# A change to a kernel

A Trainium2 kernel in raw Bass. Each change is traced through the code before it is run; then its result is given, and at the end why.

## The inputs

From the reference program:

~~~python
D_MODEL = 1024
BATCH = 1
SEQ = 512
DEPTH = 2
GRID_W = 64
CTX_LEN = 256
N_EVEN = (DEPTH + 1) // 2
N_ODD = DEPTH // 2
EPS = 1e-6
ROPE_THETA = 10000.0
CONV_K = 5
Q_BLOCK = 128
DN_HEADS = 8
DN_DK = 128
DN_DV = 128
DN_CHUNK = 64
SSD_HEADS = 16
SSD_HEAD_DIM = 64
SSD_GROUPS = 2
SSD_STATE = 128
SSD_CHUNK = 128
SSD_INNER = SSD_HEADS * SSD_HEAD_DIM
DA_HEADS = 8
DA_DIM = 64
MLA_HEADS = 8
MLA_Q_RANK = 512
MLA_KV_RANK = 256
MLA_NOPE = 128
MLA_ROPE = 64
MLA_V = 128
FFN_HIDDEN = ((8 * D_MODEL + 3 * 256 - 1) // (3 * 256)) * 256
DN_QK = DN_HEADS * DN_DK
DN_VW = DN_HEADS * DN_DV
SSD_BC = SSD_GROUPS * SSD_STATE
EV_CONV = 2 * DN_QK + DN_VW + SSD_INNER + 2 * SSD_BC
EV_GATE = DN_VW + SSD_INNER
EV_SMALL = 4 * DN_HEADS + 2 * SSD_HEADS
EV_IN = EV_CONV + EV_GATE + EV_SMALL
EV_CONV_SPLITS = [DN_QK, 2 * DN_QK, 2 * DN_QK + DN_VW, 2 * DN_QK + DN_VW + SSD_INNER, 2 * DN_QK + DN_VW + SSD_INNER + SSD_BC]
EV_MIX = DN_VW + SSD_INNER
DA_QK = DA_HEADS * 2 * DA_DIM
~~~

The reference program's inputs, by name, type and shape:

~~~text
x: float32 [1, 512, 1024]
c: float32 [1, 1024]
ctx: float32 [1, 256, 1024]
c_ctx: float32 [1024]
ada_w: float32 [2, 1024, 6144]
ada_b: float32 [2, 6144]
norm_mix: float32 [2, 1024]
norm_ffn: float32 [2, 1024]
ffn_w_in: float32 [2, 1024, 5632]
ffn_w_out: float32 [2, 2816, 1024]
ev_w_in: float32 [1, 1024, 6720]
ev_conv_w: float32 [1, 5, 4608]
ev_conv_b: float32 [1, 4608]
dn_a_log: float32 [1, 2, 8]
dn_dt_bias: float32 [1, 2, 8]
dn_norm: float32 [1, 128]
ssd_a_log: float32 [1, 2, 16]
ssd_dt_bias: float32 [1, 2, 16]
ssd_d: float32 [1, 16]
ssd_norm: float32 [1, 1024]
ev_w_out: float32 [1, 2048, 1024]
od_w_in: float32 [1, 1024, 3904]
da_q_norm: float32 [1, 64]
da_k_norm: float32 [1, 64]
da_lambda: float32 [1, 4, 64]
da_sub_norm: float32 [1, 128]
mla_q_a_norm: float32 [1, 512]
mla_w_uq: float32 [1, 512, 1536]
mla_kv_a_norm: float32 [1, 256]
mla_w_ukv: float32 [1, 256, 2048]
mla_q_norm: float32 [1, 192]
mla_k_norm: float32 [1, 192]
od_w_out: float32 [1, 2048, 1024]
~~~

## The kernel

This version passes the check below. Parts that the changes do not touch are left out, as marked.

~~~python
import math
from contextlib import ExitStack
import numpy as np
import concourse.bass as bass
from concourse import mybir
P = 128
D = 1024
KD = D // P
LAT = 512
CTX = 256
T = LAT + CTX
NT = T // P
# ... lines 13 to 120 left out
SQUARED = {r: [(k, (0, 1)) for k in range(WHOLE[r])] + [(k, (x,)) for x in range(2) for k in range(WHOLE[r], KD)] for r in (1, 2, 3)}
SQUARED0 = {r: sum(len(SQUARED[x]) for x in range(1, r)) for r in (1, 2, 3)}
ADDED = {r: [(k, parts) for k, parts in SQUARED[r] if 0 < k < KD - 1] for r in (1, 2, 3)}
# ... lines 124 to 130 stand in the diff
          "ss_su": ("rec_su", 20), "ss_ssum": ("dn_ss", 2), "sd_turn": ("dn_x6", 12), "sd_bc": ("dn_y5", 12), "sd_tok": ("dn_kv", 24),
          "sd_gf": ("dn_gg", 10), "sd_e": ("dn_e", 12), "sd_rhs": ("dn_rhs", 24), "sd_rha": ("dn_sq", 4),
          "ss_sq": ("dn_orec", 12), "ss_ln": ("dn_oln", 12), "ss_root": ("dn_og", 12), "sd_high": ("dn_y6", 12),
          "sd_low": ("dn_ot", 12), "sd_cb": ("dn_at", 36), "sd_gm": ("dn_ke", 12), "sd_m": ("rec_acc", 12),
          "sd_yi": ("rec_sd", 16), "ss_t": ("rec_t", 20), "ss_acc": ("rec_o", 24), "ss_s": ("rec_s", 20),
# ... lines 136 to 143 stand in the diff
    v = np.zeros((P, SMALL), np.float32)
    def put(col, src):
        src = np.asarray(src).reshape(-1, P)
        v[:, col:col + src.shape[0]] = src.T
# ... lines 148 to 161 left out
    for col, src in ((V_DAQ, a["da_q_norm"]), (V_DAK, a["da_k_norm"]),
                     (V_MQR, a["mla_q_norm"][:, P:P + 64]), (V_MKR, a["mla_k_norm"][:, P:P + 64])):
# ... lines 164 to 176 left out
    S = schedule()
# ... lines 178 to 211 left out
def ada_blocks(w):
# ... lines 213 to 217 left out
    rows = np.asarray(w).transpose(0, 2, 1).reshape(48, 2, P, D).transpose(0, 2, 1, 3)
# ... lines 219 to 221 left out
def build(nc, a, out, scr):
    f32, f32r = mybir.dt.float32, mybir.dt.float32r
    ALU, ACT, AX = mybir.AluOpType, mybir.ActivationFunctionType, mybir.AxisListType
    ds = bass.ds
    S = schedule()
    whole = ExitStack()
    table = {}
    def sig(name):
        name = SHARED[name][0] if name in SHARED else name
        if name not in table:
            table[name] = whole.enter_context(nc.semaphore(name))
        return table[name]
    def past(name):
        return SHARED[name][1] if name in SHARED else 0
    def tile(stack, name, shape, dt=f32):
        return stack.enter_context(nc.sbuf_tensor(name, [P] + shape, dt))
    with whole:
# ... lines 239 to 256 left out
        ps = whole.enter_context(nc.psum_tensor("ps", [P, 8, 512], f32))
# ... lines 258 to 271 left out
        with ExitStack() as st:
# ... lines 273 to 290 left out
            with ExitStack() as s2:
                Gh, Gl = tile(s2, "Gh", [8, T], f32r), tile(s2, "Gl", [8, T], f32r)
                sgb = [tile(s2, f"sgb{j}", [T]) for j in range(2)]
                hdb = [tile(s2, f"hdb{j}", [T]) for j in range(2)]
                adl = tile(s2, "adl", [2, D])
# ... lines 296 to 302 stand in the diff
        with ExitStack() as st:
            tile(st, "mixed", [96 * 256])
            with ExitStack() as s2:
                mst = [tile(s2, f"mst{j}", [T]) for j in range(4)]
# ... lines 307 to 356 left out
        def place(name, kb, shape, dt=f32):
            with ExitStack() as st:
                if kb:
                    tile(st, f"{name}_at", [256 * kb])
                return tile(st, name, shape, dt)
# ... lines 362 to 371 left out
        cbd = place("cbd", 14, [P + NT * 32])
        cbf, dte = cbd[:, 0:P], cbd[:, P:P + NT * 32].rearrange("p (t n) -> p t n", t=NT)
        grows, heads_of = place("grows", 32, [T], f32r), place("heads_of", 72, [32 * 64], f32r)
        MhL, MhC = place("MhL", 32, [16, LAT], f32r), place("MhC", 80, [16, CTX], f32r)
        MlL, MlC = place("MlL", 64, [8, LAT], f32r), place("MlC", 96, [8, CTX], f32r)
# ... lines 377 to 392 stand in the diff
            for e in ("pe", "act", "dve", "pool"):
                eng.wait_ge(sig(f"{e}_phase"), k)
        def phase_end(eng, name, n=1):
            eng.drain().then_inc(sig(f"{name}_phase"), n)
        def loop(eng, n, body, first=0):
# ... lines 398 to 401 left out
        class Link:
            def __init__(self, eng, name, start=0):
                self.eng, self.sem, self.n = eng, sig(name), start
            def __call__(self, ins):
                self.n = self.n + 1
                ins.then_inc(self.sem, 1)
                self.eng.wait_ge(self.sem, self.n)
        def wide(t, k=KD, w=256):
            return t[:, 0:k * w].rearrange("p (k n) -> p k n", k=k)
        def load_slab(sp, n, i):
            w = width(n, i)
            sp.wait_ge(sig("slab_lo"), 2 * i + n + 1)
            for x in range(2):
                h = slice(x * w // 2, (x + 1) * w // 2)
                src = a["slabs"][n + 2 * i, :, h] if type(i) is int else \
                    a["slabs"][ds(2 * i + n, 1), :, h].rearrange("a p n -> p (a n)")
                sp.dma_start(raw[n % 2][:, h], src).then_inc(sig(f"slab_in{n % 2}"), 16)
# ... lines 419 to 425 left out
        def hi_slab(act, n, i, before=None):
# ... lines 427 to 430 left out
            nc.scalar.activation(Wh[n % 2][:, 0:w], raw[n % 2][:, 0:w], ACT.Copy).then_inc(sig("slab_hi"), 1)
# ... lines 432 to 436 left out
        scr_p = scr["chunks"].rearrange("m p t -> p m t")
        vscr = scr["values"]
        mix_p = scr["mix"].rearrange("m p t -> p m t")
        def product(pe, pair, use, lhs, rhs, k, w, m=P, order=None, ready=None, cols=None, done="gemm_done", span=None):
            if use is not None:
                pe.wait_ge(sig(f"gemm_evac{pair}"), use + 1)
            for s, c in enumerate(order or range(k)):
# ... lines 444 to 447 left out
                for b, at, t0, t1 in cols or ((0, 0, 0, min(w, 512)), (1, 0, 512, w)):
# ... lines 449 to 453 left out
                    last = nc.tensor.matmul(o, lhs(c)[1], rhs(c, t0, t1)[0], start=False, stop=(s == k - 1))
# ... lines 455 to 459 left out
        def pe_wide(pe, name, k, hh, hl, w, ready=None, r=None):
# ... lines 461 to 539 left out
        def pe_fo_split(pe):
            n0, ns, u0, c0 = S["fo02"]
            first, n = sum(GROUPS[:2]), GROUPS[2]
            def chunk(k, j, **more):
# ... lines 544 to 550 left out
                at = (k % 2) * P
# ... lines 552 to 654 left out
            nc.tensor.matmul(ps[:, 5, 384:386], ones, lam[:, 6:8], start=True, stop=True).then_inc(sig("lam_sum"), 1)
# ... lines 656 to 833 left out
        def unit(slot, d, last=NT - 1, first=0):
# ... lines 835 to 841 left out
        def scol(j, c, d, g, h0=0, n=8):
            at = 16 + 16 * d + 8 * g + h0
            return gcol[:, j, c, at:at + n]
        def pe_ssd(pe):
# ... lines 846 to 874 left out
            def within(n):
# ... lines 876 to 880 left out
                for h in range(8):
                    half = slice(64 * (h % 2), 64 * (h % 2) + 64)
# ... lines 883 to 885 left out
            def read(slot, d):
# ... lines 887 to 893 left out
                if n:
                    name, count = read_free(slot, d)
# ... lines 896 to 899 left out
            def spread(slot, d):
# ... lines 901 to 910 left out
                for j in range(4):
                    at = 16 * g + 8 * d + 2 * j
# ... lines 913 to 970 left out
        UNITS = []
        for first, n, w, span, gain, r in ((0, 8, LAT, 64, V_DAQ, 0), (8, 8, T, 64, V_DAK, 1), (36, 1, T, 64, V_MKR, 3),
                                           (16, 8, LAT, P, V_MQN, None), (24, 4, LAT, 64, V_MQR, 2), (28, 8, T, P, V_MKN, None)):
            for m in range(n):
                UNITS.append((first + m, w, span, gain, r, sum(x[4] is not None for x in UNITS)))
        QKV = []
# ... lines 977 to 985 left out
        STORED = [x for x in QKV if x[3] != "latent"]
        ROOTS = [x for x in QKV if x[3] == "unit" or x[3] == "latent" and x[4] in (3, 5)]
        def chunk_width(x):
            return UNITS[x[4]][1] if x[3] == "unit" else T if x[3] == "rows" or x[4] >= 4 else LAT
        def latent(t, k):
            at = LAT * min(k, 4) + T * max(k - 4, 0)
# ... lines 992 to 1029 left out
        def pe_sums(pe, x):
# ... lines 1031 to 1036 left out
            first, last = (True, True) if kind == "unit" else (m in (0, 4), m in (3, 5))
# ... lines 1038 to 1045 left out
            ins.then_inc(sig("un_ss" if kind == "unit" else "la_ss"), 1)
        def pe_qkv1(pe):
            pe.wait_ge(sig("ada_taken"), ADA_ROWED + 64)
            for q, x in enumerate(QKV):
                name, n, cc = x[0:3]
                if name == "uq1" and x[4] == 17:
                    pe.wait_ge(sig("la_lo"), 6)
                    pe.wait_ge(sig("la_hi"), 6)
# ... lines 1054 to 1058 left out
        for hh in range(2):
# ... lines 1060 to 1065 left out
        def group_first(n):
            return 28 * (n // 12) + sum(len(groups_of(m)) for m in range(n % 12))
        def pe_attention(pe):
# ... lines 1069 to 1105 stand in the diff
                if j == 0:
                    pe.wait_ge(sig("at_p"), past("at_p") + 12 * i + n + 1)
                pe.wait_ge(sig("at_pt"), past("at_pt") + 28 * i + g + 1)
                for s_, (b, kt) in enumerate(groups_of(n)[j]):
                    ins = nc.tensor.transpose(ps[:, 6, s_ * P:(s_ + 1) * P], prb[n % 3][:, b, kt * P:(kt + 1) * P], ident)
                ins.then_inc(sig("at_tr"), 1)
            def output(i, n, j):
                g, groups = group_first(n) + j, groups_of(n)
                kind, hh, x = ITEMS[n % 12]
                if j == 0:
                    pe.wait_ge(sig("at_o"), past("at_o") + 12 * i + n + 1)
# ... lines 1117 to 1123 stand in the diff
                                           pT[g % 4][:, y * w // P:(y + 1) * w // P, :], start=(kt == 0), stop=(kt == NT - 1))
                if j == len(groups) - 1:
                    ins.then_inc(sig("at_pv"), 1)
            def turn(i, first, last):
# ... lines 1128 to 1143 left out
            pe.wait_ge(sig("un_sin"), 21)
# ... lines 1145 to 1212 left out
        def act_high(act, r, w, layer, part, k):
            act.wait_ge(sig("mod_done"), 8 * r + k + 1)
            c = 48 * layer + 8 * part + k
            x, dst = mdl[k % 4], mdl[k % 4] if k % 2 else Hh[:, k, :]
# ... lines 1217 to 1224 left out
        def act_square(act, r, j):
            k, parts = SQUARED[r][j]
            t0, t1 = HALVES[r][parts[0]][0], HALVES[r][parts[-1]][1]
            dst = nrs if k == 0 else nsl
            if 0 < k < KD - 1:
                y = ADDED0[r] + ADDED[r].index((k, parts))
                dst = nsq[y % 2]
# ... lines 1232 to 1240 left out
        def act_part_high(act, r, x, k):
            layer, part, _ = NORM_OF[r]
            hh, (t0, t1) = H1h if r == 3 else Hh, HALVES[r][x]
            act.wait_ge(sig("nq_md"), 16 * (r - 1) + 8 * x + k + 1)
            src, bias = nmd[k % 4][:, 0:t1 - t0], mod[:, int(t0 >= LAT), 48 * layer + 8 * part + k:48 * layer + 8 * part + k + 1]
# ... lines 1246 to 1591 left out
        def act_late(act, name, i, jj):
            if name not in LATE:
                return
            u, per, half, _ = late_chunk(name, i, jj)
# ... lines 1596 to 1601 left out
        def act_ffn(act, layer, w):
            for grp, n in enumerate(GROUPS):
                name = f"fi{layer}{grp}"
                def hidden(i, jj, u0):
# ... lines 1606 to 1613 left out
                    elif jj == 0:
                        act.wait_ge(sig("nq_ld"), 16)
                        act.dma_start(adl[:, :, :], a["cond"]).then_inc(sig("small_in"), 16)
                    else:
                        act.wait_ge(sig("small_in"), 64)
# ... lines 1619 to 1621 left out
                if (layer, grp) == (0, 2):
                    act_fo_split(act)
# ... lines 1624 to 1642 stand in the diff
                act.wait_ge(sig("at_tr"), 28 * i + group_first(n) + 8 - len(groups_of(n - 1)) - len(groups_of(n - 2)))
                st, b0 = stat[n % 3], 3 * (n % 2)
                for x in range(2):
                    ins = nc.scalar.activation(prb[n % 3][:, x, :], banks(b0, 3, 2 * T)[:, x * T:(x + 1) * T], ACT.Exp,
                                               bias=st[:, x:x + 1], scale=(64 if kind == "da" else 192) ** -0.5,
# ... lines 1648 to 1654 left out
            def taken(i, n):
                kind, hh, x = ITEMS[n % 12]
                act.wait_ge(sig("at_pv"), past("at_pv") + 12 * i + n + 4)
                w, c = (P, x * P) if kind == "da" else (2 * P, 2 * x * P)
                nc.scalar.activation(att[:, ds(2 * i + (hh if kind == "da" else 8 + hh), 1), c:c + w], ps[:, 7:8, 0:w], ACT.Copy)\
# ... lines 1660 to 1676 stand in the diff
                        copied(k, m, j)
                        if j == 0 and not (first and n == 1):
# ... lines 1679 to 1686 stand in the diff
                turn(i, False, False)
            turn(3, False, True)
# ... lines 1689 to 1693 left out
        def scalar_program(act):
# ... lines 1695 to 1697 left out
            act.wait_ge(sig("small_in"), 32)
            act.wait_ge(sig("ones_set"), 2)
# ... lines 1700 to 1702 left out
            nc.scalar.activation(gWh[:, :], graw[:, :], ACT.Copy).then_inc(sig("gate_hi"), 1)
# ... lines 1704 to 1707 left out
            nc.scalar.activation(grow[0:64, :], pairbank(1, T)[0:64, :], ACT.Copy).then_inc(sig("gate_rows"), 1)
            def gates():
                act.wait_ge(sig("gate_step"), 3)
                nc.scalar.activation(bet[:, :, :], gts[:, :, 0:16], ACT.Exp, scale=-1.0).then_inc(sig("gate_exp"), 1)
                nc.scalar.activation(spw[1][:, :, :], spw[1][:, :, :], ACT.Exp).then_inc(sig("gate_exp"), 1)
                nc.scalar.activation(alog[:, :], alog[:, :], ACT.Exp).then_inc(sig("gate_exp"), 1)
                nc.scalar.activation(lam[:, 2:4], lam[:, 0:2], ACT.Exp).then_inc(sig("gate_exp"), 1)
# ... lines 1715 to 1731 left out
            for s in range(10):
                if s < 8:
# ... lines 1734 to 1736 left out
                    nc.scalar.activation(Ah[:, 8 + s, :], att[:, 8 + s, :], ACT.Copy).then_inc(sig("an_hi"), 1)
# ... lines 1738 to 1745 left out
                if s >= 2:
                    act.wait_ge(sig("an_n"), past("an_n") + s - 1)
                    nc.scalar.activation(Ah[:, s - 2, :], att[:, s - 2, :], ACT.Copy).then_inc(sig("an_hi"), 1)
            act_out(act, "out1", 3)
# ... lines 1750 to 1756 stand in the diff
                w = chunk_width(x)
                act.wait_ge(sig("gemm_done"), chunk + 1)
                if kind == "latent":
                    nc.scalar.activation(latent(Lr, m), pairbank(cc, w), ACT.Copy).then_inc(sig("la_sq"), 1)
                else:
# ... lines 1762 to 1767 left out
                    ins.then_inc(sig("un_raw"), 1)
# ... lines 1769 to 1774 left out
            def rooted(x):
# ... lines 1776 to 1779 left out
                unit = kind == "unit"
                act.wait_ge(sig("un_ss" if unit else "la_ss"), m + 1)
                if y >= 2:
                    v = ROOTS[y - 2]
                    act.wait_ge(sig("un_done" if v[3] == "unit" else "la_n"), v[4] + 1)
                rs = urs[y % 2][:, 0:w]
                nc.scalar.activation(rs, banks(6, 2, w), ACT.Ln, scale=1.0 / (UNITS[m][2] if unit else 512 if m == 3 else 256),
# ... lines 1787 to 1792 stand in the diff
            for q, x in enumerate(QKV):
# ... lines 1794 to 1799 left out
                        act_part_high(act, 2, 1, k)
# ... lines 1801 to 1806 stand in the diff
                        latent_high(k)
# ... lines 1808 to 1816 stand in the diff
                for jj in range(2):
                    if not (last and jj == 1 and not prefetch):
# ... lines 1819 to 1831 left out
        def pool_deltanet(pool, g):
# ... lines 1833 to 1847 left out
            nc.gpsimd.tensor_copy(bpad[:, :, 0:24].rearrange("p d (c x) -> p d c x", c=NT),
                                  bet[:, :, :].rearrange("p c (d x) -> p d c x", d=2)[:, :, :, ds(4 * g, 4)]).then_inc(sig("dn_gg"), 1)
            nc.gpsimd.memset(bpad[:, :, 24:32], 0.0)
            nc.gpsimd.memset(KEc[:, :, 24:32], 0.0).then_inc(sig("dn_z"), 1)
# ... lines 1852 to 1854 left out
            nc.gpsimd.memset(Vall[:, :, :, :].rearrange("p d i n -> p (d i n)"), 0.0).then_inc(sig("dn_z"), 1)
# ... lines 1856 to 1896 left out
        def pool_ssd(pool):
# ... lines 1898 to 1905 left out
            def faded(slot, d):
# ... lines 1907 to 1910 left out
                pool.wait_ge(sig("ss_ch"), past("ss_ch") + READS.index((g, k, d)) + 1)
                h = hst[g][d][:, :].rearrange("p (h n) -> p h n", h=8)
                nc.gpsimd.tensor_tensor(h, h, scol(4, c, d, g).unsqueeze(2).broadcast_to([P, 8, 64]), ALU.mult).then_inc(sig("ss_sd"), 1)
            def scaled(slot, d):
# ... lines 1915 to 1918 left out
                pool.wait_ge(sig("sd_tok"), past("sd_tok") + 2 * SITEMS.index((g, c)) + 2)
                if k:
                    pool.wait_ge(sig("ss_su"), past("ss_su") + UPDATES.index((g, k - 1, d)) + 1)
                at = 16 * d + 8 * g
                nc.gpsimd.tensor_tensor(sxs[g][d][:, :].rearrange("p (h n) -> p h n", h=8),
                                        xtok[:, g, c, :].rearrange("p (h n) -> p h n", h=8),
                                        dte[:, c, at:at + 8].unsqueeze(2).broadcast_to([P, 8, 64]), ALU.mult).then_inc(sig("ss_x"), 1)
# ... lines 1926 to 1936 left out
            for i in range(-1, max(SFIN) + 1):
# ... lines 1938 to 1946 left out
                scaled(i + 1, 0)
# ... lines 1948 to 1971 stand in the diff
            nc.gpsimd.memset(csil[:, :, :], 0.0)
            nc.gpsimd.memset(epsc[:, 0:1], EPS)
            nc.gpsimd.memset(epsc[:, 1:2], P * EPS).then_inc(sig("ones_set"), 1)
            lo_slab(pool, 0, 0)
            pool.wait_ge(sig("gate_hi"), 1)
            nc.gpsimd.tensor_tensor(gWl[:, :], graw[:, :], gWh[:, :].bitcast(f32), ALU.subtract).then_inc(sig("gate_lo"), 1)
# ... lines 1978 to 1982 left out
            for j in range(2):
                for e in (0, 514, 772):
                    nc.gpsimd.memset(ubuf[j][:, e:e + 2], 0.0).then_inc(sig("edges"), 1)
# ... lines 1986 to 1998 left out
            for grp in range(3):
                pool_stage(pool, f"fi0{grp}")
# ... lines 2001 to 2010 stand in the diff
            for s, k in enumerate(ATT_ORDER):
                pool.wait_ge(sig("an_hi"), past("an_hi") + s + 1)
                nc.gpsimd.tensor_tensor(Al[:, k, :], att[:, k, :], Ah[:, k, :].bitcast(f32), ALU.subtract).then_inc(sig("an_lo"), 1)
# ... lines 2014 to 2034 left out
        def dve_gains(dve, r):
            layer, part, gain = NORM_OF[r]
# ... lines 2037 to 2040 left out
        def dve_part(dve, r, x, between=None):
            layer, part, _ = NORM_OF[r]
# ... lines 2043 to 2050 left out
            def low(k):
# ... lines 2052 to 2079 left out
        def dve_late(dve, name, i, jj):
            if name not in LATE:
                return
            u, per, half, call = late_chunk(name, i, jj)
# ... lines 2084 to 2095 left out
            at = slice(0, 2) if per == 2 else slice(jj, jj + 1)
# ... lines 2097 to 2175 left out
        def dve_deltanet(dve, g):
# ... lines 2177 to 2242 left out
            def bank(b):
# ... lines 2244 to 2378 left out
                nc.vector.tensor_tensor(lc, ctx, MhC[:, c, :].bitcast(f32), ALU.subtract).then_inc(sig("mix_lo"), 1)
# ... lines 2380 to 2436 left out
        def dve_added(dve, r, k, x=None):
            parts = (0, 1) if x is None else (x,)
# ... lines 2439 to 2512 left out
        def dve_qkv1(dve):
            def squared(x):
                name, n, cc, kind, m, use, chunk = x
                w, z, e = chunk_width(x), SQUARES.index(x), STORED.index(x)
                dve.wait_ge(sig("un_raw"), m + 1)
# ... lines 2518 to 2520 left out
            def unit(x):
# ... lines 2522 to 2524 left out
                if r is not None:
                    q, t0 = usin, LAT
                    dve.wait_ge(sig("un_raw"), m + 1)
                    if rv:
                        dve.wait_ge(sig("un_sin"), rv)
                    nc.vector.stream_shuffle(ps[:, 5, :], v[:, 0:LAT], [lane ^ 16 for lane in range(32)]).then_inc(sig("un_rot"), 1)
                    if m:
                        dve.wait_ge(sig("un_done"), m)
                    dve.wait_ge(sig("un_rot"), rv + 1)
                    nc.vector.scalar_tensor_tensor(q[:, :], ps[:, 5, :], vec[:, V_SWAP + r:V_SWAP + r + 1], sin, ALU.mult, ALU.mult)\
                        .then_inc(sig("un_sin"), 1)
                    nc.vector.scalar_tensor_tensor(ucos[:, :], v[:, 0:LAT], vec[:, gain:gain + 1], cos, ALU.mult, ALU.mult)\
                        .then_inc(sig("un_cos"), 1)
                    dve.wait_ge(sig("un_sin"), rv + 1)
# ... lines 2539 to 2542 left out
                if r is not None:
                    ins = nc.vector.tensor_tensor(v[:, 0:LAT], q[:, :], rs[:, 0:LAT], ALU.mult)
# ... lines 2545 to 2550 stand in the diff
                    v = latent(Lr, k)
                    w = chunk_width(x)
                    nc.vector.scalar_tensor_tensor(v, v, vec[:, V_QA + k:V_QA + k + 1], urs[ROOTS.index(x) % 2][:, 0:w], ALU.mult, ALU.mult)\
                        .then_inc(sig("la_n"), 1)
            def latent_low(k):
                dve.wait_ge(sig("la_hi"), k + 1)
# ... lines 2557 to 2563 left out
            for q, x in enumerate(QKV):
                name, n, cc, kind, m, use, chunk = x
                if kind == "unit" and m > 16:
# ... lines 2567 to 2572 stand in the diff
                if (name, m) == ("dv1", 3):
# ... lines 2574 to 2579 stand in the diff
                st, b0 = stat[n % 3], 3 * (n % 2)
                dve.wait_ge(sig("at_s"), past("at_s") + 12 * i + n + 1)
                nc.vector.tensor_reduce(st[:, 0:2], banks(b0, 3, 2 * T).rearrange("p (x t) -> p x t", x=2), AX.X, ALU.max)\
                    .then_inc(sig("at_x"), 1)
                dve.wait_ge(sig("at_x"), past("at_x") + 12 * i + n + 1)
                nc.vector.tensor_scalar(st[:, 0:2], st[:, 0:2], -(64 if kind == "da" else 192) ** -0.5, None, ALU.mult)\
                    .then_inc(sig("at_m"), 1)
            def weights(i, n):
# ... lines 2588 to 2593 left out
                if kind == "da":
                    ins.then_inc(sig("at_w"), 1)
                if kind == "ml":
                    nc.vector.tensor_scalar(pr[:, 1, :], pr[:, 1, :], st[:, 5:6], None, ALU.mult).then_inc(sig("at_p"), 1)
                    return
                nc.vector.tensor_scalar(st[:, 5:6], st[:, 5:6], lam[:, 5:6], None, ALU.mult).then_inc(sig("at_w"), 1)
                done = sum(ITEMS[m % 12][0] == "da" for m in range(n % 12)) + 8 * (n // 12) + 1
                dve.wait_ge(sig("at_w"), past("at_w") + i * 16 + 2 * done)
                nc.vector.scalar_tensor_tensor(pr[:, 0, :], pr[:, 1, :], st[:, 5:6], pr[:, 0, :], ALU.mult, ALU.add).then_inc(sig("at_p"), 1)
# ... lines 2603 to 2611 left out
        def vector_program(dve):
# ... lines 2613 to 2617 left out
            dve.wait_ge(sig("small_in"), 32)
# ... lines 2619 to 2660 left out
        def sp_stage(sp, name, start=0):
# ... lines 2662 to 2682 left out
        def sync_program(sp):
# ... lines 2684 to 2732 left out
            for g in range(2):
                sp.dma_start(sz[g][:, :, :], scr_p[:, 4 * g + 44:4 * g + 48, :]).then_inc(sig("sd_z"), 16)
# ... lines 2735 to 2741 left out
            for c in range(4, 8):
                sp.wait_ge(sig("mix_lo"), past("mix_lo") + c - 3)
                sp.dma_start(mst[c % 4][:, :], mix_p[:, c, :]).then_inc(sig(f"mix_in{c % 4}"), 16)
            for g in range(2):
                sp.wait_ge(sig("ss_out"), past("ss_out") + max(n + 1 for n, x in enumerate(FINS) if x[0] == g))
# ... lines 2747 to 2753 left out
            for n in range(n0, S["out1"][0] + 1):
# ... lines 2755 to 2759 left out
                if n == S["uq1"][0] + 1:
                    sp.wait_ge(sig("gemm_done"), S["uq1"][3])
# ... lines 2762 to 2764 left out
                    for x in STORED:
                        if x[1] == S["dv1"][0]:
                            stored(sp, STORED.index(x))
                    head_values(sp, 0, 0, 0)
                if n == S["ukv1"][0] + 2:
                    sp.wait_ge(sig("gemm_done"), S["ukv1"][3])
# ... lines 2771 to 2777 stand in the diff
                        if x[1] == S["ukv1"][0] + 1:
                            stored(sp, STORED.index(x))
# ... lines 2780 to 2791 stand in the diff
                    sp.wait_ge(sig("at_pv"), past("at_pv") + 12 * i + 6 * hh - 3)
                    for x in range(2):
# ... lines 2794 to 2797 left out
            for k in range(KD):
                sp.wait_ge(sig(f"gemm_evac{k % 2}"), u0 + k // 2 + 2)
                sp.dma_start(out[k], xT[:, k, 0:LAT]).then_inc(sig("out_done"), 16)
            sp.wait_ge(sig("out_done"), past("out_done") + 16 * KD)
# ... lines 2802 to 2825 stand in the diff
            name, n, cc, kind, m, use, chunk = x
            e = STORED.index(x)
            if kind == "rows":
                sp.wait_ge(sig(f"gemm_evac{cc}"), use + 2)
# ... lines 2830 to 2838 stand in the diff
        def _(sp):
# ... lines 2840 to 2852 left out
def kernel(**inputs):
# ... lines 2854 to 2864 left out
    for name, arr in packed.items():
        arrays["in_" + name] = np.ascontiguousarray(arr, np.float32)
        a[name] = nc.dram_tensor("in_" + name, arr.shape, f32, kind="ExternalInput").ap()
    out = nc.dram_tensor("out", (KD, P, LAT), f32, kind="ExternalOutput").ap()
# ... lines 2869 to 2874 stand in the diff
    return np.ascontiguousarray(r.results[0]["out"].reshape(D, LAT).T).reshape(1, LAT, D)
~~~

## The check

Each version is built for the chip and then run in the instruction-level simulator with its race detector on. The run must end, and the outputs must be finite and agree with the reference within bounds. A version can fail by a data race, a semaphore race, a deadlock, NaN or inf, wrong values, a read of memory that it has not written, or a refusal by the build. The simulator fills memory that was never written with NaN and refuses most reads of bytes that still belong to an earlier tile.

## Change 1, to the kernel above

~~~diff
--- before.py
+++ after.py
@@ -124,7 +124,7 @@
 ADDED0 = {r: sum(len(ADDED[x]) for x in range(1, r)) for r in (1, 2, 3)}
 SPLIT0 = {r: sum(KD - WHOLE[x] for x in range(1, r)) for r in (1, 2, 3)}
 NORM_OF = {1: (0, 3, V_NFFN), 2: (1, 0, V_NMIX + 8), 3: (1, 3, V_NFFN + 8)}
-SHARED = {"out_done": ("x_in0", 16), "mkr_in": ("x_in2", 16), "dn_z": ("gate_exp", 4), "dn_w": ("edges", 6),
+SHARED = {"out_done": ("x_in0", 16), "kr_in": ("x_in2", 16), "un_hi": ("rstd_ln", 1), "un_lo": ("rstd_done", 1), "uh0": ("sd_in0", 48), "uh1": ("sd_in1", 48), "dn_z": ("gate_exp", 4), "dn_w": ("edges", 6),
           "dn_r6": ("gate_hi", 1), "dn_tx0": ("silu_c", 2), "late_c": ("gate_hi", 3), "dn_tx1": ("gate_rows", 1), "dn_qk": ("gates_done", 1),
           "dn_kc": ("gate_turned", 1), "dn_sv": ("gate_step", 26), "dn_ks": ("gate_lo", 1), "dn_kr": ("lam_step", 1),
           "sd_tr": ("dn_tr", 12), "sd_d": ("dn_d", 12), "sd_y": ("dn_kk", 12), "ss_ch": ("rec_ks", 20),
@@ -136,8 +136,8 @@
           "ss_out": ("rec_r", 20), "ss_x": ("rec_vs", 20), "ss_sd": ("rec_m", 20), "ss_zm": ("rec_ob", 24),
           "sd_dte": ("rec_vn", 24), "ss_ecp": ("dn_x5", 12), "ss_ec": ("dn_xe5", 12), "x_back0": ("ld_dk", 32), "x_back1": ("ld_dq", 32),
           "at_x": ("un_rot", 21), "at_m": ("un_add", 21), "at_s": ("un_ss", 37), "at_r": ("un_rec", 37),
-          "at_q0": ("consts_in", 16), "at_q1": ("small_in", 64), "at_hd": ("mix_hi", 16), "at_ld": ("mix_lo", 16),
-          "at_hm": ("lam_sum", 1), "at_lm": ("ones_set", 2), "at_w": ("un_root", 37), "at_p": ("un_raw", 37), "at_half": ("un_sin", 21), "an_hi": ("la_hi", 6),
+          "da_in0": ("consts_in", 16), "da_in1": ("small_in", 64), "ml_in0": ("mix_hi", 16), "ml_in1": ("lam_sum", 1),
+          "at_w": ("un_root", 37), "at_p": ("un_raw", 37), "at_half": ("un_sin", 21), "an_hi": ("la_hi", 6),
           "an_lo": ("la_lo", 6), "an_n": ("la_n", 6), "an_rec": ("la_rec", 2), "an_root": ("la_root", 2),
           "an_sq": ("la_sq", 6), "an_ss": ("la_ss", 6)}
 def small_vectors(a):
@@ -296,7 +296,8 @@
             with ExitStack() as s2:
                 ebuf = [tile(s2, f"ebuf{j}", [T]) for j in range(4)]
                 usq, urs = ([tile(s2, f"{n}{j}", [T]) for j in range(2)] for n in ("usq", "urs"))
-                tile(s2, "unused", [4096])
+                uh, ul = ([tile(s2, f"{n}{j}", [T], f32r) for j in range(2)] for n in ("uh", "ul"))
+                tile(s2, "unused", [1024])
                 with ExitStack() as s3:
                     Lr = tile(s3, "Lr", [4 * LAT + 2 * T])
                 Ll, Lh = tile(s2, "Ll", [4 * LAT + 2 * T], f32r), tile(s2, "Lh", [4 * LAT + 2 * T], f32r)
@@ -377,16 +378,15 @@
         sx = [xT[:, 4 * g:4 * g + 4, :] for g in range(2)]
         sflat = raws[:, :, :].rearrange("p a n -> p (a n)")
         sB, sC = ([sflat[:, 2048 * x + g * T:2048 * x + (g + 1) * T] for g in range(2)] for x in range(2))
-        aqr, akr = place("aqr", 64, [LAT]), place("akr", 66, [T])
-        mrr, mkrr = place("mrr", 78, [LAT]), place("mkrr", 10, [T])
-        mq, mk = [place("mq0", 2, [LAT]), place("mq1", 90, [LAT])], [place("mk0", 4, [T]), place("mk1", 94, [T])]
-        aqh, aql, akh, akl = ([place(f"{n}{j}", at + (104, 80)[j], [w], f32r) for j in range(2)]
-                              for n, at, w in (("aqh", 0, LAT), ("aql", 2, LAT), ("akh", 4, T), ("akl", 7, T)))
-        mrh, mrl = ([place(f"{n}{j}", at + (120, 90)[j], [w], f32r) for j in range(2)] for n, at, w in (("mrh", 10, LAT), ("mrl", 12, LAT)))
-        krh, krl = place("krh", 134, [T], f32r), place("krl", 137, [T], f32r)
-        av, mv = [place("av0", 69, [T]), place("av1", 140, [T])], [place("mv0", 13, [T]), place("mv1", 143, [T])]
-        prb = [place(f"prb{j}", at, [2, T]) for j, at in enumerate((72, 114, 18))]
-        pT = [place(f"pT{j}", 24 + 2 * j, [4, P]) for j in range(4)]
+        def split(name, kb, shape):
+            return place(name, kb, shape, f32r)
+        das, dak, dal, mkh, mkl, mqh, mql, mrs = ([split(f"{n}{j}", at + (b0, b1)[j], shape) for j in range(2)] for n, at, b0, b1, shape in (
+            ("das", 0, 64, 80, [2, LAT]), ("dak", 4, 64, 80, [2, T]), ("dal", 10, 64, 80, [T]), ("mkh", 0, 2, 93, [T]), ("mkl", 3, 2, 93, [T]),
+            ("mqh", 0, 10, 99, [LAT]), ("mql", 2, 10, 99, [LAT]), ("mrs", 4, 10, 99, [LAT])))
+        krh, krl = split("krh", 18, [T]), split("krl", 21, [T])
+        av, mv = [place("av0", 77, [T]), place("av1", 138, [T])], [place("mv0", 26, [T]), place("mv1", 29, [T])]
+        prb = [place(f"prb{j}", 120 + 6 * j, [2, T]) for j in range(3)]
+        pT = [place(f"pT{j}", 8 * j, [4, P]) for j in range(4)]
         stats = place("stat", 146, [24])
         stat = [stats[:, 8 * j:8 * j + 8] for j in range(3)]
         def phase_begin(eng, k):
@@ -1069,37 +1069,39 @@
             def scores(i, n):
                 kind, hh, x = ITEMS[n % 12]
                 if x == 0:
-                    low = "at_ld" if kind == "da" else "at_lm"
-                    pe.wait_ge(sig(low), past(low) + 2 * (i + n // 12) + hh + 1)
+                    name, count = (f"da_in{hh}", 144) if kind == "da" else (f"ml_in{hh}", 96)
+                    pe.wait_ge(sig(name), past(name) + count * (i + n // 12) + count)
                     if kind == "ml":
-                        pe.wait_ge(sig(f"at_in{hh}1"), 48 * (i + n // 12) + 48)
+                        pe.wait_ge(sig("kr_in"), past("kr_in") + 48)
                 pe.wait_ge(sig("at_e"), past("at_e") + 12 * i + n + 1)
                 b0 = 3 * (n % 2)
-                def part(b, t0, t1, bank, c, h, l, first, last, rows=slice(0, P)):
-                    tq = slice(x * P, (x + 1) * P) if kind == "da" else slice((2 * x + b) * P, (2 * x + b + 1) * P)
-                    passes = ((h[0], h[1]), (h[0], l[1]), (l[0], h[1]))
-                    return lambda y: nc.tensor.matmul(ps[:, bank, c:c + t1 - t0], passes[y][0][rows, tq], passes[y][1][rows, t0:t1],
-                                                      start=first and y == 0, stop=last and y == 2, skip_group_check=True)
-                def four(h, l, first, last, split):
-                    return [part(b, t0, t1, bank, c, h, l, first and (b, t0) != (0, 512), last,
-                                 slice(64 * b, 64 * b + 64) if split else slice(0, P))
-                            for b, t0, t1, bank, c in ((1, 0, 256, b0 + 1, 256), (0, 0, 512, b0, 0), (0, 512, T, b0 + 1, 0), (1, 256, T, b0 + 2, 0))]
-                if kind == "ml":
-                    for b, t0, t1, bank, c in ((1, 0, 256, b0 + 1, 256), (0, 0, 512, b0, 0), (0, 512, T, b0 + 1, 0), (1, 256, T, b0 + 2, 0)):
-                        nc.tensor.matmul(ps[:, bank, c:c + t1 - t0], mq[hh][:, (2 * x + b) * P:(2 * x + b + 1) * P], mk[hh][:, t0:t1],
-                                         start=((b, t0) != (0, 512)), stop=False, skip_group_check=True)
-                    parts = four((mrh[hh], krh), (mrl[hh], krl), False, True, True)
+                four = ((1, 0, 256, b0 + 1, 256), (0, 0, 512, b0, 0), (0, 512, T, b0 + 1, 0), (1, 256, T, b0 + 2, 0))
+                if kind == "da":
+                    def full(b, tq, t0, t1):
+                        return ((das[hh][:, b, tq], dak[hh][:, b, t0:t1]),)
+                    def rest(b, tq, t0, t1):
+                        rows = slice(64 * b, 64 * b + 64)
+                        return das[hh][rows, b, tq], dal[hh][rows, t0:t1]
                 else:
-                    parts = four((aqh[hh], akh[hh]), (aql[hh], akl[hh]), True, True, True)
-                for y in range(3):
-                    ins = parts[0](y)
+                    def full(b, tq, t0, t1):
+                        qh, ql, kh, kl = (t[hh] for t in (mqh, mql, mkh, mkl))
+                        return ((qh[:, tq], kh[:, t0:t1]), (qh[:, tq], kl[:, t0:t1]), (ql[:, tq], kh[:, t0:t1]),
+                                (mrs[hh][:, tq], krh[:, t0:t1]))
+                    def rest(b, tq, t0, t1):
+                        return mrs[hh][0:64, tq], krl[0:64, t0:t1]
+                def queries(b):
+                    return slice(x * P, (x + 1) * P) if kind == "da" else slice((2 * x + b) * P, (2 * x + b + 1) * P)
+                for b, t0, t1, bank, c in four:
+                    for y, (q, k) in enumerate(full(b, queries(b), t0, t1)):
+                        nc.tensor.matmul(ps[:, bank, c:c + t1 - t0], q, k, start=(y == 0 and (b, t0) != (0, 512)), stop=False,
+                                         skip_group_check=True)
+                for y, (b, t0, t1, bank, c) in enumerate(four):
                     if y == 2:
+                        pe.wait_ge(sig("at_half"), past("at_half") + 12 * i + n + 1)
+                    q, k = rest(b, queries(b), t0, t1)
+                    ins = nc.tensor.matmul(ps[:, bank, c:c + t1 - t0], q, k, start=False, stop=True, skip_group_check=True)
+                    if y == 0:
                         ins.then_inc(sig("at_half"), 1)
-                    parts[1](y)
-                pe.wait_ge(sig("at_half"), past("at_half") + 12 * i + n + 1)
-                for y in range(3):
-                    parts[2](y)
-                    ins = parts[3](y)
                 ins.then_inc(sig("at_s"), 1)
             def turned(i, n, j):
                 g = group_first(n) + j
@@ -1117,7 +1119,7 @@
                 pe.wait_ge(sig("at_pt"), past("at_pt") + 28 * i + g + 2)
                 v_, w = (av, P) if kind == "da" else (mv, 2 * P)
                 if j == 0 and x == 0:
-                    pe.wait_ge(sig(f"at_in{hh}{int(kind == 'ml')}"), (48 if kind == "ml" else 16) * (i + n // 12 + 1))
+                    pe.wait_ge(sig(f"at_in{hh}{int(kind == 'ml')}"), 16 * (i + n // 12 + 1))
                 for y in range(3 if kind == "da" else 2):
                     kt = groups[j][y][1] if kind == "da" else groups[j][2 * y][1]
                     ins = nc.tensor.matmul(ps[:, 7, 0:w], v_[hh][:, kt * P:(kt + 1) * P],
@@ -1624,19 +1626,7 @@
                 else:
                     act_stage(act, f"fo{layer}{grp}", None if layer else lambda i, jj, u0: act_late(act, f"fo0{grp}", i, jj),
                               prefetch=not (layer and grp == 2))
-        def act_high_da(act, i, hh):
-            act.wait_ge(sig("at_q0"), past("at_q0") + 64 * i + 32 * hh + 32)
-            nc.scalar.activation(aqh[hh][:, :], aqr[:, :], ACT.Copy)
-            nc.scalar.activation(akh[hh][:, :], akr[:, :], ACT.Copy).then_inc(sig("at_hd"), 1)
         def act_attention(act):
-            def high_da(i, hh):
-                act_high_da(act, i, hh)
-            def high_kr():
-                act.wait_ge(sig("mkr_in"), past("mkr_in") + 32)
-                nc.scalar.activation(krh[:, :], mkrr[:, :], ACT.Copy)
-            def high_ml(i, hh):
-                act.wait_ge(sig("at_q1"), past("at_q1") + 64 * i + 32 * hh + 32)
-                nc.scalar.activation(mrh[hh][:, :], mrr[:, :], ACT.Copy).then_inc(sig("at_hm"), 1)
             def exps(i, n):
                 kind, hh, x = ITEMS[n % 12]
                 act.wait_ge(sig("at_m"), past("at_m") + 12 * i + n + 1)
@@ -1660,17 +1650,6 @@
                     .then_inc(sig("at_o"), 1)
             def turn(i, first, last):
                 for n in range(12):
-                    if n in (2, 4):
-                        if first and n == 2:
-                            phase_begin(act, 12)
-                            for j in range(4):
-                                act.wait_ge(sig(f"ustore{j}"), 16 * len(STORED[j::4]))
-                        if not first:
-                            act.wait_ge(sig("at_s"), past("at_s") + 12 * i + (-1 if n == 2 else 0))
-                        (high_da if n == 2 else high_ml)(i, 1)
-                    if n in (8, 10) and not last:
-                        act.wait_ge(sig("at_s"), past("at_s") + 12 * i + (5 if n == 8 else 6))
-                        (high_da if n == 8 else high_ml)(i + 1, 0)
                     m = n - 1 if n else 11
                     k = i if n else i - 1
                     for j in range(0 if first and n == 0 else len(groups_of(m))):
@@ -1679,8 +1658,6 @@
                             taken(k if m else k - 1, (m - 1) % 12)
                     if not (last and n == 11):
                         exps(i, n + 1)
-            high_kr()
-            high_ml(0, 0)
             exps(0, 0)
             turn(0, True, False)
             with act.Fori(1, 3) as i:
@@ -1750,7 +1727,16 @@
             act_ffn(act, 1, LAT)
         def stored_free(eng, e):
             if e >= 4:
-                eng.wait_ge(sig(f"ustore{e % 4}"), 16 * (e // 4))
+                x = STORED[e - 4]
+                if x[3] == "unit":
+                    eng.wait_ge(sig("un_lo"), past("un_lo") + x[4] + 1)
+                else:
+                    eng.wait_ge(sig(f"ustore{e % 4}"), 16 * rows_stored(e - 4))
+        def rows_stored(e):
+            return sum(x[3] == "rows" for x in STORED[e % 4:e + 1:4])
+        def high_free(eng, m):
+            if m >= 2:
+                eng.wait_ge(sig(f"uh{m % 2}"), past(f"uh{m % 2}") + 32 * (m // 2))
         def act_qkv1(act):
             def taken(x):
                 name, n, cc, kind, m, use, chunk = x
@@ -1787,6 +1773,13 @@
                                      bias=epsc[:, 0:1]).then_inc(sig("un_root" if unit else "la_root"), 1)
                 rooted_by(act, y)
                 nc.scalar.activation(rs, rs, ACT.Exp, scale=-0.5).then_inc(sig("un_rec" if unit else "la_rec"), 1)
+            def unit_high(x):
+                if x[3] != "unit":
+                    return
+                m, e, w = x[4], STORED.index(x), chunk_width(x)
+                act.wait_ge(sig("un_done"), m + 1)
+                high_free(act, m)
+                nc.scalar.activation(uh[m % 2][:, 0:w], ebuf[e % 4][:, 0:w], ACT.Copy).then_inc(sig("un_hi"), 1)
             def latent_high(k):
                 act.wait_ge(sig("la_n"), k + 1)
                 nc.scalar.activation(latent(Lh, k), latent(Lr, k), ACT.Copy).then_inc(sig("la_hi"), 1)
@@ -1801,6 +1794,8 @@
                 taken(x)
                 if q:
                     rooted(QKV[q - 1])
+                if q > 1:
+                    unit_high(QKV[q - 2])
                 if (kind, m) == ("unit", 16):
                     act.sem_inc(sig("gemm_evac1"), 1)
                     for k in range(4):
@@ -1808,9 +1803,9 @@
                 if (name, m) == ("dv1", 1):
                     for k in (4, 5):
                         latent_high(k)
-                if (n, cc) == (S["uq1"][0] + 4, 0):
-                    act_high_da(act, 0, 0)
             rooted(QKV[-1])
+            unit_high(QKV[-2])
+            unit_high(QKV[-1])
         def pool_stage(pool, name, prefetch=True, first=0):
             n0, ns, _, c0 = S[name]
             def body(i, last):
@@ -1948,24 +1943,6 @@
                 scaled(i + 1, 1)
                 for x in SFIN.get(i, ()):
                     gated(x)
-        def pool_low_da(pool, i, hh):
-            pool.wait_ge(sig("at_hd"), past("at_hd") + 2 * i + hh + 1)
-            nc.gpsimd.tensor_tensor(aql[hh][:, :], aqr[:, :], aqh[hh][:, :].bitcast(f32), ALU.subtract)
-            nc.gpsimd.tensor_tensor(akl[hh][:, :], akr[:, :], akh[hh][:, :].bitcast(f32), ALU.subtract).then_inc(sig("at_ld"), 1)
-        def pool_attention(pool):
-            def low_ml(i, hh):
-                pool.wait_ge(sig("at_hm"), past("at_hm") + 2 * i + hh + 1)
-                if type(i) is int and i + hh == 0:
-                    nc.gpsimd.tensor_tensor(krl[:, :], mkrr[:, :], krh[:, :].bitcast(f32), ALU.subtract)
-                nc.gpsimd.tensor_tensor(mrl[hh][:, :], mrr[:, :], mrh[hh][:, :].bitcast(f32), ALU.subtract).then_inc(sig("at_lm"), 1)
-            low_ml(0, 0)
-            with pool.Fori(0, 3) as i:
-                pool_low_da(pool, i, 1)
-                low_ml(i, 1)
-                pool_low_da(pool, i + 1, 0)
-                low_ml(i + 1, 0)
-            pool_low_da(pool, 3, 1)
-            low_ml(3, 1)
         def gpsimd_program(pool):
             pool.sem_inc(sig("slab_lo"), 2)
             nc.gpsimd.memset(ones, 1.0).then_inc(sig("ones_set"), 1)
@@ -2001,10 +1978,7 @@
                 pool_stage(pool, f"fo0{grp}")
             for name in ("qk1", "lat1", "dv1", "uq1", "ukv1"):
                 pool_stage(pool, name, prefetch=(name != "ukv1"))
-                if name == "uq1":
-                    pool_low_da(pool, 0, 0)
             phase_end(pool, "pool", 9)
-            pool_attention(pool)
             phase_end(pool, "pool")
             phase_begin(pool, 13)
             lo_slab(pool, S["out1"][0], 0)
@@ -2545,6 +2519,14 @@
                 if w > t0:
                     ins = nc.vector.scalar_tensor_tensor(v[:, t0:w], v[:, t0:w], vec[:, gain:gain + 1], rs[:, t0:w], ALU.mult, ALU.mult)
                 ins.then_inc(sig("un_done"), 1)
+            def unit_low(x):
+                if x[3] != "unit":
+                    return
+                m, e, w = x[4], STORED.index(x), chunk_width(x)
+                dve.wait_ge(sig("un_hi"), past("un_hi") + m + 1)
+                high_free(dve, m)
+                nc.vector.tensor_tensor(ul[m % 2][:, 0:w], ebuf[e % 4][:, 0:w], uh[m % 2][:, 0:w].bitcast(f32), ALU.subtract)\
+                    .then_inc(sig("un_lo"), 1)
             def latent_normed(x):
                 dve.wait_ge(sig("la_rec"), x[4] // 2)
                 for k in range(4) if x[4] == 3 else (4, 5):
@@ -2567,6 +2549,8 @@
                     squared(x)
                 if q:
                     ended(QKV[q - 1])
+                if q > 1:
+                    unit_low(QKV[q - 2])
                 if (name, m) == ("dv1", 1):
                     for k in range(4):
                         latent_low(k)
@@ -2574,6 +2558,8 @@
                     for k in (4, 5):
                         latent_low(k)
             ended(QKV[-1])
+            unit_low(QKV[-2])
+            unit_low(QKV[-1])
         def dve_attention(dve):
             def maxima(i, n):
                 kind, hh, x = ITEMS[n % 12]
@@ -2771,7 +2757,8 @@
                     for e in (unit_store(16), unit_store(17), unit_store(25), unit_store(29)):
                         stored(sp, e)
                     for half in range(2):
-                        sp.dma_start(mkrr[64 * half:64 * half + 64, :], scr["chunks"][36, 0:64, :]).then_inc(sig("mkr_in"), 16)
+                        sp.dma_start(krh[64 * half:64 * half + 64, :].bitcast(f32), scr["chunks"][36, 0:64, :]).then_inc(sig("kr_in"), 16)
+                    sp.dma_start(krl[0:64, :].bitcast(f32), scr["lows"][36, 0:64, :]).then_inc(sig("kr_in"), 16)
                     heads_ml(sp, 0, 0)
                 if n == S["ukv1"][0] + 4:
                     for x in STORED:
@@ -2780,12 +2767,14 @@
                     head_values(sp, 0, 0, 1)
             phase_begin(sp, 12)
             for j in range(4):
-                sp.wait_ge(sig(f"ustore{j}"), 16 * len(STORED[j::4]))
+                sp.wait_ge(sig(f"ustore{j}"), 16 * sum(x[3] == "rows" for x in STORED[j::4]))
+            for j in range(2):
+                sp.wait_ge(sig(f"uh{j}"), past(f"uh{j}") + 32 * len(range(j, len(UNITS), 2)))
             heads_da(sp, 0, 1)
             heads_ml(sp, 0, 1)
             for x in range(2):
                 head_values(sp, 0, 1, x)
-            with sp.Fori(1, 4) as i:
+            for i in range(1, 4):
                 for hh in range(2):
                     heads_da(sp, i, hh)
                     heads_ml(sp, i, hh)
@@ -2802,24 +2791,32 @@
         def unit_store(m):
             return [STORED.index(x) for x in STORED if x[3:5] == ("unit", m)][0]
         def stored(sp, e):
-            sp.wait_ge(sig(f"ustore{e % 4}"), 16 * (e // 4 + 1))
-        def head_rows(i, m, w):
-            return scr["chunks"][2 * i + m, :, 0:w] if type(i) is int else scr_p[:, ds(2 * i + m, 1), 0:w].rearrange("p a t -> p (a t)")
+            m = STORED[e][4]
+            if STORED[e][3] == "unit":
+                sp.wait_ge(sig(f"uh{m % 2}"), past(f"uh{m % 2}") + 32 * (m // 2 + 1))
+            else:
+                sp.wait_ge(sig(f"ustore{e % 4}"), 16 * rows_stored(e))
+        def head_rows(name, row, n, w):
+            return scr[name].rearrange("m p t -> (m p) t")[row:row + n, 0:w]
         def heads_da(sp, i, hh):
-            if type(i) is not int or i + hh:
-                sp.wait_ge(sig("at_ld"), past("at_ld") + 2 * i + hh)
-            sp.dma_start(aqr[:, :], head_rows(i, hh, LAT)).then_inc(sig("at_q0"), 16)
-            sp.dma_start(akr[:, :], head_rows(i, hh + 8, T)).then_inc(sig("at_q0"), 16)
+            if i:
+                sp.wait_ge(sig("at_s"), past("at_s") + 12 * i + 6 * hh - 7)
+            row = 2 * P * i + P * hh
+            for b in range(2):
+                for half in range(2):
+                    rows = slice(64 * half, 64 * half + 64)
+                    sp.dma_start(das[hh][rows, b, :].bitcast(f32), head_rows(("chunks", "lows")[half ^ b], row + 64 * b, 64, LAT)).then_inc(sig(f"da_in{hh}"), 16)
+                    sp.dma_start(dak[hh][rows, b, :].bitcast(f32), head_rows("chunks", row + 8 * P + 64 * b, 64, T)).then_inc(sig(f"da_in{hh}"), 16)
+            sp.dma_start(dal[hh][:, :].bitcast(f32), head_rows("lows", row + 8 * P, P, T)).then_inc(sig(f"da_in{hh}"), 16)
         def heads_ml(sp, i, hh):
-            if type(i) is not int or i + hh:
-                sp.wait_ge(sig("at_lm"), past("at_lm") + 2 * i + hh)
-            rows64 = scr["chunks"].rearrange("m p t -> (m p) t")
-            for half in range(2):
-                sp.dma_start(mrr[64 * half:64 * half + 64, :], rows64[ds(24 * P + 128 * i + 64 * hh, 64), 0:LAT]).then_inc(sig("at_q1"), 16)
+            if i:
+                sp.wait_ge(sig("at_s"), past("at_s") + 12 * i + 6 * hh - 6)
+            row = 2 * P * i + P * hh
+            for half, name in enumerate(("chunks", "lows")):
+                sp.dma_start((mqh, mql)[half][hh][:, :].bitcast(f32), head_rows(name, row + 16 * P, P, LAT)).then_inc(sig(f"ml_in{hh}"), 16)
+                sp.dma_start((mkh, mkl)[half][hh][:, :].bitcast(f32), head_rows(name, row + 28 * P, P, T)).then_inc(sig(f"ml_in{hh}"), 16)
+                sp.dma_start(mrs[hh][64 * half:64 * half + 64, :].bitcast(f32), head_rows(name, P * i + 64 * hh + 24 * P, 64, LAT)).then_inc(sig(f"ml_in{hh}"), 16)
         def head_values(sp, i, hh, x):
-            if x:
-                sp.dma_start(mq[hh][:, 0:LAT], head_rows(i, hh + 16, LAT)).then_inc(sig(f"at_in{hh}1"), 16)
-                sp.dma_start(mk[hh][:, 0:T], head_rows(i, hh + 28, T)).then_inc(sig(f"at_in{hh}1"), 16)
             sp.dma_start((av, mv)[x][hh][:, :].rearrange("p (t n) -> p t n", n=P),
                          vscr[x].rearrange("(t p) n -> p t n", p=P)[:, :, ds(256 * i + P * hh, P)]).then_inc(sig(f"at_in{hh}{x}"), 16)
         def store_chunk(sp, x):
@@ -2830,9 +2827,11 @@
                 src = ebuf[e % 4][:, :].rearrange("p (t n) -> p t n", t=3)
                 dst = vscr[int(name == "ukv1")].rearrange("(t p) n -> p t n", p=P)[:, 3 * cc:3 * cc + 3, 256 * (m // 2):256 * (m // 2) + 256]
             else:
-                sp.wait_ge(sig("un_done"), m + 1)
                 first, w = UNITS[m][0:2]
-                src, dst = ebuf[e % 4][:, 0:w], scr["chunks"][first, :, 0:w]
+                for name, t, dst in (("un_hi", uh, "chunks"), ("un_lo", ul, "lows")):
+                    sp.wait_ge(sig(name), past(name) + m + 1)
+                    sp.dma_start(scr[dst][first, :, 0:w], t[m % 2][:, 0:w].bitcast(f32)).then_inc(sig(f"uh{m % 2}"), 16)
+                return
             sp.dma_start(dst, src).then_inc(sig(f"ustore{e % 4}"), 16)
         block = whole.enter_context(nc.Block())
         @block.sync
@@ -2869,6 +2868,7 @@
     kw = {}
     scr = {"chunks": nc.dram_tensor("chunks", (52, P, T), f32, **kw).ap(),
            "values": nc.dram_tensor("values", (2, T, D), f32, **kw).ap(),
+           "lows": nc.dram_tensor("lows", (37, P, T), f32, **kw).ap(),
            "mix": nc.dram_tensor("mix", (16, P, T), f32, **kw).ap()}
     build(nc, a, out, scr)
     r = run_bass_kernel_spmd(nc, [arrays], core_ids=[0])
~~~

### Trace

1. The hunks, in order.
- SHARED: `kr_in` on x_in2; `un_hi`/`un_lo` on rstd_ln/rstd_done; `uh0`/`uh1` on sd_in0/1; `da_in0/1`, `ml_in0/1` on consts_in, small_in, mix_hi, lam_sum.
- Tiles: `uh`, `ul` replace part of `unused`.
- `place`: new das, dak, dal, mkh, mkl, mqh, mql, mrs; krh, krl, av, mv, prb, pT move.
- PE `scores`: new waits, operands and `at_half` position; `output` waits 16 per turn.
- ACT: attention splits and `phase_begin(act, 12)` go; `stored_free` changes, `unit_high` comes.
- Pool: low halves removed. DVE: `unit_low` added.
- SP: kr loads, final waits, unrolled loop, `heads_*`, `store_chunk`; DRAM `lows`.

2. Stack size. The old `unused` is 4096*4 = 16 KiB. The new tiles are 4 of 768*4 = 3 KiB, which is 12 KiB, plus 1024*4 = 4 KiB. The total is 16 KiB, so Ll and Lh do not move.

3. Placed map in KiB.
- Head 0: das 64-68, dak 68-74, dal 74-77; av0 77-80.
- Head 1: das 80-84, dak 84-90, dal 90-93; mkh 93-96, mkl 96-99, mqh 99-101, mql 101-103, mrs 103-105.
- Low part: pT0 0-2, mkh0 2-5, mkl0 5-8, pT1 8-10, mqh0 10-12, mql0 12-14, mrs0 14-16, pT2 16-18, krh 18-21, krl 21-24, pT3 24-26, mv0 26-29, mv1 29-32.
- High part: prb 120-138, av1 138-141, stat at 146.
No two attention tiles overlap.

4. Do early loads hit live `uh`/`ul`? The absolute start of that stack is left out. The old early writes aqh0..akl0 at 104-114 and prb1 at 114-120 cover exactly 16 KiB, which fits `unused` at 104-120. The new map leaves 105-120 empty. On that reading ebuf is 80-92, usq 92-98, urs 98-104, uh/ul 104-116, Ll 120-134, Lh 134-148. Mrs1 ends at 105 and touches uh0, but it is loaded after `phase_begin(sp, 12)` and the final `uh{j}` waits. This remains an inference. What occupied 72-80 when heads_da(0,0) is issued cannot be read.

5. ACT without its phase wait. prb0..2 lie on Ll and the start of Lh under that reading. ACT reaches `exps(0, 0)` after every `taken`, each with `act.wait_ge(sig("gemm_done"), chunk + 1)`, so the PE has finished reading them. ACT no longer writes 80-104, which was what the removed `phase_begin` and ustore waits protected. Closed on that map.

6. Unit split. ACT iteration q runs taken(q), rooted(q-1), unit_high(q-2). The last waits `un_done` m+1, which DVE gives in iteration q-1. DVE iteration q runs squared(q), ended(q-1), unit_low(q-2), which waits `un_hi` from ACT iteration q. No cycle between the two. The tail handles -2 and -1, so every item is covered.

7. Reuse of ebuf. For e >= 4 with a unit at e-4 the wait is `un_lo` m+1; that increment follows DVE's read, which follows ACT's read. At least four items separate them, and unit_low(q-4) runs in DVE iteration q-2. For rows the count is 16*rows_stored(e-4), matching rows alone incrementing ustore. Reuse of uh/ul: m=2 waits 48+32, the two DMAs of m=0; m=36 waits 48+576, eighteen earlier even units. Since unit m+2 cannot be written before that total, its increments cannot fill m's count.

8. Can SP hang in `store_chunk`? Its low store needs DVE iteration q+2. With two chunks per slab, the second item of slab n needs slab n+1's second chunk. Unit 16 seems alone in its slab, and q+2 is then in the next one. The exact place of the calls is left out. ACT's requirement for the store of item q-4 at iteration q matches the old `taken` requirement. No cycle is shown.

9. Counts. heads_da issues 4+4+1 = 9 DMAs, 144; PE waits base + 144*(turn+1). heads_ml issues 6, 96. kr_in gets 3, 48. Values get 16 per turn. Final uh waits: 32*19 and 32*18, for units 0..36. All agree.

10. Buffer turnover. For i=1, hh=0 heads_da waits at_s base+5, ml base+6; for hh=1, base+11 and base+12. The removed ACT waits gave the same counts for the same heads (`12 * i + 5`, `+ 6`, `12 * i - 1`, `12 * i`). ITEMS is left out, but its last uses agree. at_s is attached to the item's last matmul, and the Trainium skill (TensorE page) says matmuls complete in program order, so earlier reads are over. Each load batch starts only after the PE's previous full-count wait for that head, so shared counts do not blur.

11. Semaphore mixing. `ml_in0` begins DMA increments at mix_hi = 16 and `ml_in1` at lam_sum = 1, both earlier incremented by compute. The Trainium skill's DMA page says a DMA semaphore should be dedicated, be 0 at first DMA use, and be waited at multiples of 16. PE waits 97, 193 on lam_sum. Arithmetic is exact: 1+96 is met only by six full completions. No earlier waiter on lam_sum is printed after that point, but a stricter builder or checker rule would bite here. Open as a risk, not a shown fault.

12. Score values, da. b=0: das rows 0-63 high, 64-127 low; b=1: reversed through `half ^ b`. dak has the high keys in both halves, so K=128 gives qh*kh + ql*kh. `rest` uses rows 64b, where das is high and dal is branch b's low. For ml: three products, mrs with krh for two rope terms, and high times `krl[0:64]` for the third. Rows 64-127 of krl are unwritten and unread. Low row index 36 fits the 37 chunks. Rope row 24P+128i+64hh matches four chunks.

13. PSUM flags. In bank b0+1 the block (1,0,256) starts and clears the bank; (0,512,T) does not start, finds clear bits at columns 0-255 and overwrites, then accumulates. Banks b0 and b0+2 each start once. Row tiles: the `rest` matmul y=0 for da is rows 64-127 in b0+1, and y=2 is rows 0-63 in the same bank. The skill's PSUM page reports a collision for unordered row tiles. `ins.then_inc(sig("at_half"), 1)` at y=0 and the wait before y=2 close it. y=1 and y=3 use other banks.

14. Written before read. krh and krl follow `stored` on unit 16, whose uh0 wait is 48+32*9 and covers both high and low DRAM stores. Later heads follow the totals. The check for heads_da(0,0) lies in left-out lines. The f32r halves were already rounded by the ACT and DVE outputs, so a DMA through `bitcast(f32)` keeps the values. DVE's `ul` operands are all SBUF.

15. Weighing. No printed line shows a fault. Remaining risks are the unseen occupant of 64-80 and 0-29 at early loads, the DMA use of mix_hi/lam_sum, and SP store placement. The riskiest access is the row-64/row-0 pair into bank b0+1, closed by `pe.wait_ge(sig("at_half"), ...)` at y == 2. The forecast is a pass.

Verdict before the run: it passes the check (chance of passing: 66 in 100).

### Result

The version passed the check. It also gave the right result on a Trainium2 chip.

## Why change 1 passed

A near version read memory that it had not written, or went out of bounds:

~~~text
RuntimeError: Attempt to read data for sbuf tensor das0 (id: 227) accessed memory that's potentially conflicting with
  - das0_in (line 237, 
~~~

From that version to this one:

~~~diff
--- before.py
+++ after.py
@@ -380,5 +380,5 @@
         sB, sC = ([sflat[:, 2048 * x + g * T:2048 * x + (g + 1) * T] for g in range(2)] for x in range(2))
         def split(name, kb, shape):
-            return place(f"{name}_in", kb, shape), place(name, kb, shape, f32r)
+            return place(name, kb, shape, f32r)
         das, dak, dal, mkh, mkl, mqh, mql, mrs = ([split(f"{n}{j}", at + (b0, b1)[j], shape) for j in range(2)] for n, at, b0, b1, shape in (
             ("das", 0, 64, 80, [2, LAT]), ("dak", 4, 64, 80, [2, T]), ("dal", 10, 64, 80, [T]), ("mkh", 0, 2, 93, [T]), ("mkl", 3, 2, 93, [T]),
@@ -1079,15 +1079,15 @@
                 if kind == "da":
                     def full(b, tq, t0, t1):
-                        return ((das[hh][1][:, b, tq], dak[hh][1][:, b, t0:t1]),)
+                        return ((das[hh][:, b, tq], dak[hh][:, b, t0:t1]),)
                     def rest(b, tq, t0, t1):
                         rows = slice(64 * b, 64 * b + 64)
-                        return das[hh][1][rows, b, tq], dal[hh][1][rows, t0:t1]
+                        return das[hh][rows, b, tq], dal[hh][rows, t0:t1]
                 else:
                     def full(b, tq, t0, t1):
-                        qh, ql, kh, kl = (t[hh][1] for t in (mqh, mql, mkh, mkl))
+                        qh, ql, kh, kl = (t[hh] for t in (mqh, mql, mkh, mkl))
                         return ((qh[:, tq], kh[:, t0:t1]), (qh[:, tq], kl[:, t0:t1]), (ql[:, tq], kh[:, t0:t1]),
-                                (mrs[hh][1][:, tq], krh[1][:, t0:t1]))
+                                (mrs[hh][:, tq], krh[:, t0:t1]))
                     def rest(b, tq, t0, t1):
-                        return mrs[hh][1][0:64, tq], krl[1][0:64, t0:t1]
+                        return mrs[hh][0:64, tq], krl[0:64, t0:t1]
                 def queries(b):
                     return slice(x * P, (x + 1) * P) if kind == "da" else slice((2 * x + b) * P, (2 * x + b + 1) * P)
@@ -2758,6 +2758,6 @@
                         stored(sp, e)
                     for half in range(2):
-                        sp.dma_start(krh[0][64 * half:64 * half + 64, :], scr["chunks"][36, 0:64, :]).then_inc(sig("kr_in"), 16)
-                    sp.dma_start(krl[0][0:64, :], scr["lows"][36, 0:64, :]).then_inc(sig("kr_in"), 16)
+                        sp.dma_start(krh[64 * half:64 * half + 64, :].bitcast(f32), scr["chunks"][36, 0:64, :]).then_inc(sig("kr_in"), 16)
+                    sp.dma_start(krl[0:64, :].bitcast(f32), scr["lows"][36, 0:64, :]).then_inc(sig("kr_in"), 16)
                     heads_ml(sp, 0, 0)
                 if n == S["ukv1"][0] + 4:
@@ -2806,7 +2806,7 @@
                 for half in range(2):
                     rows = slice(64 * half, 64 * half + 64)
-                    sp.dma_start(das[hh][0][rows, b, :], head_rows(("chunks", "lows")[half ^ b], row + 64 * b, 64, LAT)).then_inc(sig(f"da_in{hh}"), 16)
-                    sp.dma_start(dak[hh][0][rows, b, :], head_rows("chunks", row + 8 * P + 64 * b, 64, T)).then_inc(sig(f"da_in{hh}"), 16)
-            sp.dma_start(dal[hh][0][:, :], head_rows("lows", row + 8 * P, P, T)).then_inc(sig(f"da_in{hh}"), 16)
+                    sp.dma_start(das[hh][rows, b, :].bitcast(f32), head_rows(("chunks", "lows")[half ^ b], row + 64 * b, 64, LAT)).then_inc(sig(f"da_in{hh}"), 16)
+                    sp.dma_start(dak[hh][rows, b, :].bitcast(f32), head_rows("chunks", row + 8 * P + 64 * b, 64, T)).then_inc(sig(f"da_in{hh}"), 16)
+            sp.dma_start(dal[hh][:, :].bitcast(f32), head_rows("lows", row + 8 * P, P, T)).then_inc(sig(f"da_in{hh}"), 16)
         def heads_ml(sp, i, hh):
             if i:
@@ -2814,7 +2814,7 @@
             row = 2 * P * i + P * hh
             for half, name in enumerate(("chunks", "lows")):
-                sp.dma_start((mqh, mql)[half][hh][0][:, :], head_rows(name, row + 16 * P, P, LAT)).then_inc(sig(f"ml_in{hh}"), 16)
-                sp.dma_start((mkh, mkl)[half][hh][0][:, :], head_rows(name, row + 28 * P, P, T)).then_inc(sig(f"ml_in{hh}"), 16)
-                sp.dma_start(mrs[hh][0][64 * half:64 * half + 64, :], head_rows(name, P * i + 64 * hh + 24 * P, 64, LAT)).then_inc(sig(f"ml_in{hh}"), 16)
+                sp.dma_start((mqh, mql)[half][hh][:, :].bitcast(f32), head_rows(name, row + 16 * P, P, LAT)).then_inc(sig(f"ml_in{hh}"), 16)
+                sp.dma_start((mkh, mkl)[half][hh][:, :].bitcast(f32), head_rows(name, row + 28 * P, P, T)).then_inc(sig(f"ml_in{hh}"), 16)
+                sp.dma_start(mrs[hh][64 * half:64 * half + 64, :].bitcast(f32), head_rows(name, P * i + 64 * hh + 24 * P, 64, LAT)).then_inc(sig(f"ml_in{hh}"), 16)
         def head_values(sp, i, hh, x):
             sp.dma_start((av, mv)[x][hh][:, :].rearrange("p (t n) -> p t n", n=P),
~~~

The easiest place to break was the name under which the split heads are loaded. The DMAs must write f32 rows from DRAM, while the matmuls read f32r operands.

The near version's `split` returned `place(f"{name}_in", kb, shape), place(name, kb, shape, f32r)`: two tensors on the same bytes. `das[hh][0]` was written by DMA and `das[hh][1]` was read in `full` and `rest`. The run stopped on a read of `das0` that conflicted with `das0_in`; the message names both. The rule comes from the message and the check: most reads of bytes that still belong to another tile are refused, this one among them. Waits could not help, since the fault is ownership and not order.

Here `return place(name, kb, shape, f32r)` makes one tensor. `sp.dma_start(das[hh][rows, b, :].bitcast(f32), ...)` writes it under the name that the PE reads. The same holds for dak, dal, mqh, mql, mkh, mkl, mrs, krh and krl.

The values are already split before they reach DRAM: `unit_high` and `unit_low` write f32r tiles, so a plain copy is enough. The PE waits for every load: 144 on `da_in`, 96 on `ml_in`, 48 on `kr_in`.

The near version on a chip: not run.

The trace in hindsight. The forecast was right. Steps 9, 10, 12 and 13 carry the pass. The counts recompute: 9 DMAs give 144, 6 give 96, 3 give 48; 37 units split into 19 and 18; the reuse waits are 5, 6, 11 and 12.

The near version's fault was touched only in step 14, "a DMA through `bitcast(f32)` keeps the values". That speaks of values, not of which tensor owns the bytes, and step 15 ranked the row-tile pair as riskiest instead.

Steps 4 and 5 rested on an inferred base address, step 8 on "seems alone in its slab" and unprinted store calls. The simulator pass shows no refusal there. The separate chip result shows that the DMA counts on `mix_hi` and `lam_sum` gave right values in that run.

To carry over. When a change loads matmul operands by DMA straight into an f32r buffer, check that the DMA writes the very tensor that the matmul reads (here through `bitcast(f32)`, from the kernel's own DRAM tensors `chunks` and `lows`), and not a second tensor placed at the same address.
